# A change to a kernel

A Trainium2 kernel in raw Bass. Each change is traced through the code before it is run; then its result is given, and at the end why.

## The inputs

From the reference program:

~~~python
D_MODEL = 1024
BATCH = 1
SEQ = 256
DEPTH = 1
POOL_WINDOWS = (2, 4, 8, 16)
POOL_GROUPS = 4
POOL_GROUP_DIM = 128
POOL_WIDTH = POOL_GROUPS * POOL_GROUP_DIM
SB_HEADS = 8
SB_HEAD_DIM = 64
SB_WIDTH = SB_HEADS * SB_HEAD_DIM
Q_BLOCK = 128
IN_COLS = POOL_WIDTH + 3 * SB_WIDTH + 2 * D_MODEL
N_EXPERTS = 32
TOP_K = 4
D_EXPERT = D_MODEL
SWIGLU_LIMIT = 7.0
SWIGLU_ALPHA = 1.702
EXPERT_BLOCK = 256
EPS = 1e-6
kernel_name = "hybrid_pool_stickbreaking_moe_block"
_drawn_inputs = setup_inputs
def setup_inputs(seed: int = 0) -> dict:
    key = jax.random.key(seed)
    ks = jax.random.split(key, 20)
    f32 = jnp.float32
    nrm = lambda k, shape, fan_in: jax.random.normal(k, shape, f32) * (fan_in ** -0.5)
    L = DEPTH
    return {
        "x": jax.random.normal(ks[0], (BATCH, SEQ, D_MODEL), f32),
        "norm1_g": 1.0 + 0.05 * jax.random.normal(ks[1], (L, D_MODEL), f32),
        "w_in": nrm(ks[2], (L, D_MODEL, IN_COLS), D_MODEL),
        "q_norm_g": 1.0 + 0.05 * jax.random.normal(ks[3], (L, SB_HEAD_DIM), f32),
        "k_norm_g": 1.0 + 0.05 * jax.random.normal(ks[4], (L, SB_HEAD_DIM), f32),
        "w_pool_grp": nrm(ks[5], (L, POOL_GROUPS, POOL_GROUP_DIM, POOL_GROUP_DIM), POOL_GROUP_DIM),
        "pool_scale": 1.0 + 0.1 * jax.random.normal(ks[6], (L, POOL_WIDTH), f32),
        "w_pool_up": nrm(ks[7], (L, POOL_WIDTH, D_MODEL), POOL_WIDTH),
        "w_attn_up": nrm(ks[8], (L, SB_WIDTH, D_MODEL), SB_WIDTH),
        "w_out": nrm(ks[9], (L, D_MODEL, D_MODEL), D_MODEL),
        "norm2_g": 1.0 + 0.05 * jax.random.normal(ks[10], (L, D_MODEL), f32),
        "w_router": nrm(ks[11], (L, D_MODEL, N_EXPERTS), D_MODEL),
        "b_router": 0.01 * jax.random.normal(ks[12], (L, N_EXPERTS), f32),
        "w_gate_up": nrm(ks[13], (L, N_EXPERTS, D_MODEL, 2 * D_EXPERT), D_MODEL),
        "b_gate_up": 0.01 * jax.random.normal(ks[14], (L, N_EXPERTS, 2 * D_EXPERT), f32),
        "w_down": nrm(ks[15], (L, N_EXPERTS, D_EXPERT, D_MODEL), D_EXPERT),
        "b_down": 0.01 * jax.random.normal(ks[16], (L, N_EXPERTS, D_MODEL), f32),
    }
def setup_inputs(seed=0):
    import zlib
    import numpy as np
    out = dict(_drawn_inputs(seed))
    spreads = {}
    factors = {'b_router': 3.474, 'b_gate_up': 8.0, 'b_down': 8.0, 'q_norm_g': 3.04}
    for name, (base, spread) in spreads.items():
        noise = np.random.default_rng([zlib.crc32(name.encode()), seed]).standard_normal(out[name].shape)
        drawn = base * np.exp(spread * noise) if base else spread * noise
        out[name] = __import__('jax').numpy.asarray(drawn.astype(out[name].dtype))
    for name, factor in factors.items():
        out[name] = (out[name] * factor).astype(out[name].dtype)
    return out
~~~

## The kernel

This version passes the check below. Parts that the changes do not touch are left out, as marked.

~~~python
from contextlib import ExitStack
import concourse.bass as bass
from concourse import mybir
P = 128
ALU = mybir.AluOpType
ACT = mybir.ActivationFunctionType
F32 = mybir.dt.float32
F32R = mybir.dt.float32r
BF16 = mybir.dt.bfloat16
I32 = mybir.dt.int32
U32 = mybir.dt.uint32
AX_X = mybir.AxisListType.X
WINDOWS = (2, 4, 8, 16)
TOP_K = 4
LIMIT = 7.0
ALPHA = 1.702
EPS = 1e-6
FAR = 1000.0
MASKED = -1.0e30
def hybrid_block_kernel(nc, x, norm1_g, w_in, q_norm_g, k_norm_g, w_pool_grp, pool_scale, w_pool_up,
                        w_attn_up, w_out, norm2_g, w_router, b_router, w_gate_up, b_gate_up, w_down,
                        b_down, out):
    D = x.shape[2]
    S = x.shape[1]
    T = S // P
    KD = D // P
    E = w_router.shape[2]
    HD = q_norm_g.shape[1]
    HEADS = w_attn_up.shape[1] // HD
    PAIRS = HEADS // 2
    G = len(WINDOWS)
    BLK = 512
    FH = D // 2
    SLOTS = 64
    MAX_OVER = S * TOP_K // SLOTS
    ITEMS = E + MAX_OVER
    COLS = ITEMS + 2
    NSLOT = 2 * KD
    NDOWN = KD // 2
    PAD = max(WINDOWS)
    EARLY = 5
    assert T == 2 and D == 1024 and HD == 64 and HEADS == 8 and G == 4 and E == 32
    x_t = x[0].rearrange("(t p) d -> p t d", p=P)
    out_t = out[0].rearrange("(t p) d -> t p d", p=P)
    w_in_b = w_in[0].rearrange("(k p) (b n) -> b p k n", p=P, n=BLK)
    with ExitStack() as ctx:
        def sb(name, shape, dt=F32):
            return ctx.enter_context(nc.sbuf_tensor(name, shape, dt))
        def sem(name):
            return ctx.enter_context(nc.semaphore(name))
# ... lines 51 to 55 left out
        area_m = sb("area_m", [P, 7360])
        bias_up = sb("bias_up", [3 * E, 2 * D], BF16)
        bias_down = sb("bias_down", [3 * E, D], BF16)
# ... lines 59 to 65 left out
        tiny = sb("tiny", [P, 64])
# ... lines 67 to 70 left out
        item_table = sb("item_table", [1, COLS + 2], I32)
        def carve(area, lo, *dims, dt=F32):
            n = 1
            for d in dims:
                n *= d
            words = n if dt in (F32, I32, U32) else n // 2
            v = area[:, lo:lo + words]
            if dt != F32:
                v = v.bitcast(dt)
            if len(dims) == 2:
                v = v.rearrange("p (a b) -> p a b", b=dims[1])
            if len(dims) == 3:
                v = v.rearrange("p (a b c) -> p a b c", b=dims[1], c=dims[2])
            return v
        NRAW, NHI, BW = 5, 2, KD * BLK
        HI_AT, PR_AT = 6, 5
        def buffer(name, at, dt):
            return nc.alloc_sbuf_tensor_at(name, [P, BW], dt, offset=ring_at + at * BW * 4)
        raw = [buffer(f"raw{j}", j, F32) for j in range(NRAW)]
# ... lines 90 to 94 left out
        mix_f = mix_in[:].rearrange("p a b c n -> p (a b) (c n)").bitcast(F32)
        scratch = down_ring[:].rearrange("p a b c -> p (a b c)")
        x_sb = carve(area_x, 0, T, D)
        act_f = act_in[:].rearrange("p a k n -> p a (k n)").bitcast(F32)
        hT = carve(scratch, 0, KD, S)
        kz = carve(scratch, 4096, HEADS, S)
        xn = carve(scratch, 4096, T, D)
        x1 = carve(scratch, 4096, T, D)
        squares = carve(scratch, 6144, 2, BLK)
        soft = carve(scratch, 6144, 2, 384)
        spos = carve(scratch, 6912, 2, 384)
        rest = carve(scratch, 2048, T, D)
        UW = PAD + S
        uT = carve(area_m, 0, G, UW)
        rows = carve(area_m, 0, P)
        mid_part = carve(area_m, 0, 2 * D, dt=BF16)[0:E]
        qn = carve(area_m, 1088, T, BLK)
        kn = carve(area_m, 2176, T, BLK)
        sumA = carve(area_m, 1088, G, UW)
        sumB = carve(area_m, 2176, G, UW)
        gate_p = carve(area_m, 1088, KD, S)
        stage_up = carve(area_m, 3264, 2 * D)[0:E]
        vn = carve(area_m, 3264, T, BLK)
        qT = carve(area_m, 4288, PAIRS, S)
        stage_down = carve(area_m, 5312, D)[0:E]
        attn_prob = carve(area_m, 5312, 2, 384)
        gate_a = carve(area_m, 5312, KD, S)
        grp_w = carve(area_m, 6336, G, P)
        from_key = carve(area_m, 6848, P)
        minus = carve(area_m, 6976, P)
        ident_bf = carve(area_m, 7104, P, dt=BF16)
        mask_bf = carve(area_m, 7168, P, dt=BF16)
        inv_count = carve(area_m, 7232, G, PAD)
        parts = carve(area_m, 0, T, 3 * D, dt=BF16)
        hT_items = carve(area_m, 3072, KD, P)
        y_pair = carve(area_m, 4096, D)
        place_T = carve(area_m, 5120, T, P)
# ... lines 132 to 156 left out
        glu = carve(area_x, 0, FH)
        lin = carve(area_x, 512, FH)
        sig = carve(area_x, 1024, FH)
        actT = carve(area_x, 1536, FH // P, P)
        bank = [ctx.enter_context(nc.psum_tensor(f"bank{i}", [P, 512], F32)) for i in range(8)]
        acc, (glu_b, lin_b, y_b, t_b) = bank[0:4], bank[4:8]
        s_x, s_small, s_rw = sem("x_loaded"), sem("small_loaded"), sem("gains_loaded")
        s_bias = sem("biases_loaded")
        BLOCKS = ["q", "k", "v", "u", "gp0", "gp1", "pool_up", "ga0", "ga1", "attn_up", "out0", "out1"]
        s_load = {n: sem(f"{n}_loaded") for n in BLOCKS}
        s_hi, s_lo = sem("first_parts_done"), sem("rests_done")
        s_unit, s_ev, s_ga = sem("unit_done"), sem("unit_evacuated"), sem("attn_gate_ready")
        s_sigp, s_half, s_mf, s_mhi = sem("pool_gate_ready"), sem("mix_hi"), sem("merged_sum"), sem("merged_hi")
        s_const = sem("constants_done")
        s_pool = sem("pool_order")
        s_dve, s_dve2 = sem("dve_order"), sem("dve_loop_order")
        s_act = sem("act_order")
        s_sumsq, s_mean, s_rstd = sem("sumsq_done"), sem("mean_done"), sem("rstd_done")
        s_xn, s_xT, s_hTh, s_hT = sem("xn_ready"), sem("x_transposed"), sem("hT_hi"), sem("hT_ready")
        s_rows, s_cols = sem("rows_transposed"), sem("cols_ready")
        s_proj = sem("projected")
# ... lines 178 to 180 left out
        s_z, s_ln, s_sp = sem("scores_done"), sem("ln_done"), sem("softplus_done")
        s_acc, s_prob, s_o = sem("logprob_done"), sem("prob_done"), sem("attn_done")
        s_oh, s_oT, s_mrg = sem("attnT_hi"), sem("attnT_ready"), sem("merged_ready")
        s_wo, s_x1, s_hn = sem("out_proj_done"), sem("x1_ready"), sem("hn_ready")
        s_hnT, s_hT2, s_hT3 = sem("x1_transposed"), sem("router_in_by_dve"), sem("router_in_by_act")
        s_lgT, s_lgTs, s_lg = sem("logitsT_done"), sem("logitsT_ready"), sem("logits_done")
        s_soft, s_softe = sem("softmax_in"), sem("softmax_exp")
        s_sel, s_cnt = sem("selection_ready"), sem("ranks_done")
        s_p1, s_rest, s_parts = sem("part_cast"), sem("rest_ready"), sem("parts_ready")
        s_tab, s_tabv = sem("table_matmuls"), sem("table_steps")
        s_bready = sem("biases_split")
        s_table, s_ids = sem("pairs_counted"), sem("experts_listed")
        s_sela, s_selb = sem("selector_a_ready"), sem("selector_b_ready")
        s_gl = [sem(f"gate_loaded{i}") for i in range(NSLOT)]
        s_dl = [sem(f"down_loaded{i}") for i in range(NDOWN)]
        s_gu, s_du = sem("gate_slots_used"), sem("down_slots_used")
        s_sr, s_glu, s_sig = sem("swiglu_read"), sem("glu_ready"), sem("sigmoid_ready")
# ... lines 198 to 206 left out
        NROWS = ROW_K + 1
        UNITS = [("u", 0), ("u", 1), ("gp0", 0), ("gp0", 1), ("mix", 0), ("mix", 1), ("gp1", 0), ("gp1", 1)] \
            + [("pool_up", j) for j in range(4)] + [("ga0", 0), ("ga0", 1), ("ga1", 0), ("ga1", 1)] \
            + [("attn_up", j) for j in range(4)]
        STEP = {0: 0, 1: 1, 2: 2, 3: 3, 6: 4, 7: 5}
        def used(b):
            return {0: (s_proj, 2), 1: (s_proj, 4), 2: (s_proj, 6), 3: (s_unit, 2), 4: (s_unit, 4), 5: (s_unit, 8),
                    6: (s_unit, 12), 7: (s_unit, 14), 8: (s_unit, 16), 9: (s_unit, 20), 10: (s_wo, 2),
                    11: (s_wo, 4)}[b]
        SPLIT_AT = {2: 5, 4: 6, 8: 7, 12: 8, 14: 9, 16: 10}
        def pieces(b):
            n = 4 if b == 0 else 2
            before = 0 if b == 0 else 4 + 2 * (b - 1)
            return [(i * BW // n, BW // n, before + i + 1) for i in range(n)]
        def unit_wait(eng, n):
            if UNITS[n][0].startswith("ga"):
                eng.wait_ge(s_ga, n - 11)
            else:
                eng.wait_ge(s_ev, n + 1 if n < 12 else n - 3)
        def head_bank(h):
            return 2 * (h // 2 % 3) + h % 2
        SLOT = ((4, 5, 6, 7, 8, 9, 10, 11), (0, 1, 12, 13, 2, 3, 14, 15))
        @block.sync
        def _(sp):
            sp.dma_start(x_sb, x_t).then_inc(s_x, 16)
            def load_block(b):
                n = BLOCKS[b]
                if b >= NRAW:
                    sp.wait_ge(*used(b - NRAW))
                if n in col_of:
                    src = w_in_b[col_of[n]]
                elif n.startswith("out"):
                    src = w_out[0].rearrange("(k p) (b n) -> b p k n", p=P, n=BLK)[int(n[3])]
                else:
                    src = {"pool_up": w_pool_up, "attn_up": w_attn_up}[n][0].rearrange("(k p) n -> p k n", p=P)
                sp.dma_start(raw[b % NRAW][:].rearrange("p (k n) -> p k n", n=src.shape[2]), src) \
                  .then_inc(s_load[n], 16)
            for r, src in ((ROW_G1, norm1_g), (ROW_G2, norm2_g), (ROW_PS, pool_scale)):
                n = src.shape[1] // P
                sp.dma_start(rows[r:r + n, :], src[0].rearrange("(k p) -> k p", p=P)).then_inc(s_rw, 16)
            load_block(0)
            sp.dma_start(grp_w, w_pool_grp[0].rearrange("g c d -> c g d")).then_inc(s_small, 16)
            sp.dma_start(stage_up, b_gate_up[0]).then_inc(s_bias, 16)
            sp.dma_start(stage_down, b_down[0]).then_inc(s_bias, 16)
            for b in range(1, NRAW):
                load_block(b)
            sp.dma_start(router_w[:], w_router[0].rearrange("(k p) e -> p k e", p=P)).then_inc(s_small, 16)
            sp.dma_start(router_b[:], b_router[0:1, :].to_broadcast([P, E])).then_inc(s_small, 16)
            for b in range(NRAW, len(BLOCKS)):
                load_block(b)
            def load_gate(e, half, c):
                s = SLOT[half][c]
                sp.dma_start(gate_ring[:, s, :], w_gate_up[0, e, c * P:(c + 1) * P, :]).then_inc(s_gl[s], 16)
            def load_gate_at(e, half, c):
                s = SLOT[half][c]
                sp.dma_start(gate_ring[:, s, :],
                             w_gate_up[0, bass.ds(e, 1), c * P:(c + 1) * P, :].rearrange("a p n -> (a p) n")) \
                  .then_inc(s_gl[s], 16)
            def load_down(e, c):
                sp.dma_start(down_ring[:, c], w_down[0, e, 2 * c * P:2 * (c + 1) * P, :]
                             .rearrange("(k p) n -> p k n", p=P)).then_inc(s_dl[c], 16)
            def down_src(e, c):
                return w_down[0, bass.ds(e, 1), 2 * c * P:2 * (c + 1) * P, :] \
                    .rearrange("a (k p) n -> p (a k) n", p=P)
            for c in range(KD):
                if c % 2 == 0:
                    sp.wait_ge(*used((7, 8, 9, 9)[c // 2]))
                load_gate(0, 0, c)
            for c in range(KD):
                if c % 4 == 0:
                    sp.wait_ge(*used((10, 11)[c // 4]))
# ... lines 278 to 282 left out
            with sp.Fori(1, EARLY) as i:
                for half in range(2):
                    for c in range(KD):
                        sp.wait_ge(s_gu, (i - 1) * (2 * KD) + (half * KD + c + 1))
                        load_gate_at(2 * i + half, half, c)
                    for c in range(NDOWN):
# ... lines 289 to 295 left out
            with sp.Fori(EARLY, pairs) as i:
                for half in range(2):
                    e = sp.value_load(item_table[0:1, bass.ds(2 * i + half, 1)], min_val=0, max_val=E - 1)
                    for c in range(KD):
                        sp.wait_ge(s_gu, (i - 1) * (2 * KD) + (half * KD + c + 1))
                        load_gate_at(e, half, c)
                    for c in range(NDOWN):
# ... lines 303 to 311 left out
        def _(pool):
            order = [0]
            def link(ins):
                order[0] += 1
                ins.then_inc(s_pool, 1)
                pool.wait_ge(s_pool, order[0])
            consts = [0]
            def const(ins):
                consts[0] += 1
                ins.then_inc(s_const, 1)
                pool.wait_ge(s_const, consts[0])
            def select(view, compare, fill, mult=1, step=-1, base=0, n=P):
                return nc.gpsimd.affine_select(out=view, in_=view, compare_op=compare, fill=fill, base=base,
                                               pattern=[[step, n]], channel_multiplier=mult)
            def power(dst, src, n):
                return nc.gpsimd.tensor_tensor(dst, src, tiny[:, 62:63].to_broadcast([P, n]), ALU.pow)
            link(nc.gpsimd.memset(ident[:], 0.0))
            const(select(ident[:], ALU.not_equal, 1.0))
            link(nc.gpsimd.memset(tiny[:, 62:63], -0.5))
            pool.wait_ge(s_mean, 1)
            power(tiny[:, 4:6], tiny[:, 2:4], T).then_inc(s_rstd, 1)
            pool.wait_ge(s_rstd, 1)
            link(nc.gpsimd.memset(mask_bf, 0.0))
# ... lines 335 to 358 left out
            pool.wait_ge(s_mean, 4)
            power(tiny[:, 4:6], tiny[:, 2:4], T).then_inc(s_rstd, 1)
            pool.wait_ge(s_rstd, 4)
            pool.wait_ge(s_wo, 2 * T)
# ... lines 363 to 372 left out
            for t in range(T):
                pool.wait_ge(s_p1, T + t + 1)
                nc.gpsimd.tensor_tensor(parts[:, t, 2 * D:3 * D], rest[:, t], parts[:, t, D:2 * D], ALU.subtract) \
                    .then_inc(s_parts, 1)
                pool.wait_ge(s_parts, t + 1)
        N_CONST = 17
        @block.scalar
        def _(act):
            for r, src in ((ROW_Q, q_norm_g), (ROW_K, k_norm_g)):
                for half in range(2):
                    act.dma_start(rows[r:r + 1, half * HD:(half + 1) * HD], src).then_inc(s_rw, 16)
            act.wait_ge(s_x, 16)
            for t in range(T):
                last = nc.scalar.activation(hT.rearrange("p a b -> p (a b)")[:, t * D:(t + 1) * D], x_sb[:, t],
                                            ACT.Square, accum_out=tiny[:, t:t + 1])
            last.then_inc(s_sumsq, 1)
            def split(b):
                if b >= NHI:
                    act.wait_ge(*used(b - NHI))
                act.wait_ge(s_load[BLOCKS[b]], 16)
                for lo, n, _ in pieces(b):
                    nc.scalar.activation(w_hi[b % NHI][:, lo:lo + n], raw[b % NRAW][:, lo:lo + n], ACT.Copy) \
                        .then_inc(s_hi, 1)
            act.wait_ge(s_cols, 1)
            act.wait_ge(s_xT, 1)
            act.wait_ge(s_mean, 1)
            for k in range(KD):
                nc.scalar.activation(act_in[:, 0, k, :], bank[k // 2][:, (k % 2) * S:(k % 2 + 1) * S], ACT.Copy,
                                     scale=cols[:, ROW_G1 + k:ROW_G1 + k + 1]).then_inc(s_hTh, 1)
            split(0)
            split(1)
            for n in range(2):
                for t in range(T):
                    act.wait_ge(s_proj, 1 + 2 * n + t)
                    if n:
                        act.wait_ge(s_mean, 2)
                    nc.scalar.activation(squares[:, t], bank[2 * n + t][:], ACT.Square).then_inc(s_sumsq, 1)
                split(2 + n)
            act.wait_ge(s_bready, 1)
            for t in range(T):
                act.wait_ge(s_proj, 5 + t)
                nc.scalar.activation(vn[:, t], bank[4 + t][:], ACT.Copy).then_inc(s_vn, 1)
            split(4)
            for n, (name, j) in enumerate(UNITS):
                if n in SPLIT_AT:
                    split(SPLIT_AT[n])
                t = STEP.get(n, -1)
                if 0 <= t - 1 < PAIRS:
                    for h in (2 * (t - 1), 2 * (t - 1) + 1):
                        act.wait_ge(s_acc, h + 1)
                        if h >= 2:
                            act.wait_ge(s_o, h - 1)
                        nc.scalar.activation(attn_prob[:, h % 2], bank[head_bank(h)][:, 0:384], ACT.Exp) \
                            .then_inc(s_prob, 1)
                if 0 <= t < PAIRS:
                    for h in (2 * t, 2 * t + 1):
                        act.wait_ge(s_z, h + 1)
                        if h >= 2:
                            act.wait_ge(s_sp, h - 1)
                        nc.scalar.activation(soft[:, h % 2], bank[head_bank(h)][:, 0:384], ACT.Abs).then_inc(s_act, 1)
                        act.wait_ge(s_act, 2 * h + 1)
                        nc.scalar.activation(soft[:, h % 2], soft[:, h % 2], ACT.Exp, scale=-1.0).then_inc(s_act, 1)
                        act.wait_ge(s_act, 2 * h + 2)
                        nc.scalar.activation(soft[:, h % 2], soft[:, h % 2], ACT.Ln, bias=1.0).then_inc(s_ln, 1)
                if 0 <= t - 2 < PAIRS:
                    for h in (2 * (t - 2), 2 * (t - 2) + 1):
                        act.wait_ge(s_o, h + 1)
                        r = slice(h % 2 * HD, (h % 2 + 1) * HD)
                        nc.scalar.activation(mix_in[r, 1, 0, h // 2, :], bank[head_bank(h)][r, 0:S], ACT.Copy) \
# ... lines 442 to 500 left out
        def _(dve):
            order = [0]
            def link(ins):
                order[0] += 1
                ins.then_inc(s_dve, 1)
                dve.wait_ge(s_dve, order[0])
            def tt(o, a, b, op):
                return nc.vector.tensor_tensor(o, a, b, op)
            def mean(n, view, width):
                nc.vector.tensor_scalar(view[0], view[1], 1.0 / width, EPS, ALU.mult, ALU.add).then_inc(s_mean, 1)
            for g, w in enumerate(WINDOWS):
# ... lines 512 to 514 left out
                if w < PAD:
                    nc.vector.memset(inv_count[:, g, w:PAD], 1.0 / w)
            link(nc.vector.memset(tiny[:, 63:64], 0.0))
            dve.wait_ge(s_sumsq, 1)
            mean(0, (tiny[:, 2:4], tiny[:, 0:2]), D)
            dve.wait_ge(s_rstd, 1)
            for t in range(T):
                nc.vector.tensor_scalar(xn[:, t], x_sb[:, t], tiny[:, 4 + t:5 + t], None, ALU.mult) \
                    .then_inc(s_xn, 1)
            dve.wait_ge(s_rows, 1)
            nc.vector.tensor_copy(cols[:, 0:NROWS], bank[4][:, 0:NROWS]).then_inc(s_cols, 1)
            dve.wait_ge(s_cols, 1)
            def split(b):
                for lo, n, number in pieces(b):
                    dve.wait_ge(s_hi, number)
                    tt(w_lo[b % NRAW][:, lo:lo + n], raw[b % NRAW][:, lo:lo + n], w_hi_f[b % NHI][:, lo:lo + n],
                       ALU.subtract).then_inc(s_lo, 1)
            for k in range(KD):
                dve.wait_ge(s_hTh, k // 2 * 2 + 2)
                nc.vector.scalar_tensor_tensor(out=act_in[:, 1, k, :], in0=bank[k // 2][:, (k % 2) * S:(k % 2 + 1) * S],
                                               scalar=cols[:, ROW_G1 + k:ROW_G1 + k + 1],
                                               in1=act_f[:, 0, k * S:(k + 1) * S], op0=ALU.mult,
                                               op1=ALU.subtract).then_inc(s_hT, 1)
            split(0)
            split(1)
            dve.wait_ge(s_bias, 32)
            for stage, dst in ((stage_up, bias_up), (stage_down, bias_down)):
                mid = mid_part[:, 0:stage.shape[1]]
                link(nc.vector.tensor_copy(dst[0:E, :], stage))
                link(tt(stage, stage, dst[0:E, :], ALU.subtract))
                link(nc.vector.tensor_copy(mid, stage))
                link(nc.vector.tensor_copy(dst[E:2 * E, :], mid))
                link(tt(stage, stage, mid, ALU.subtract))
                link(nc.vector.tensor_copy(dst[2 * E:3 * E, :], stage))
            nc.vector.memset(tiny[:, 63:64], 0.0).then_inc(s_bready, 1)
            for n, dst in enumerate((qn, kn)):
                v = tiny[:, 16 + 16 * n:32 + 16 * n]
                for t in range(T):
                    dve.wait_ge(s_sumsq, 2 + 2 * n + t)
                    link(nc.vector.tensor_reduce(v[:, t * HEADS:(t + 1) * HEADS],
                                                 squares[:, t].rearrange("p (h d) -> p h d", d=HD), AX_X, ALU.add))
                mean(1 + n, (v, v), HD)
                dve.wait_ge(s_rstd, 2 + n)
                for t in range(T):
# ... lines 559 to 571 left out
            for b in range(2):
                for half in range(2):
                    r = slice(half * HD, (half + 1) * HD)
                    nc.vector.tensor_scalar(kz_v[r, 2 * b:2 * b + 2, half, :],
                                            bank[b][r, :].rearrange("p (a n) -> p a n", n=S),
                                            cols[r, ROW_K:ROW_K + 1], None, ALU.mult).then_inc(s_qk, 1)
            split(4)
            for v in (uT, sumA, sumB):
                link(nc.vector.memset(v[:, :, 0:PAD], 0.0))
            for n, (name, j) in enumerate(UNITS):
                if n in SPLIT_AT:
                    split(SPLIT_AT[n])
                t = STEP.get(n, -1)
                if 0 <= t < PAIRS:
                    for h in (2 * t, 2 * t + 1):
                        dve.wait_ge(s_ln, h + 1)
                        if h >= 2:
                            dve.wait_ge(s_acc, h - 1)
                        nc.vector.scalar_tensor_tensor(out=spos[:, h % 2], in0=bank[head_bank(h)][:, 0:384],
                                                       scalar=0.0, in1=soft[:, h % 2], op0=ALU.max,
                                                       op1=ALU.add).then_inc(s_sp, 1)
                if 0 <= t - 2 < PAIRS:
                    for h in (2 * (t - 2), 2 * (t - 2) + 1):
                        dve.wait_ge(s_oh, h + 1)
                        r = slice(h % 2 * HD, (h % 2 + 1) * HD)
                        tt(mix_in[r, 1, 1, h // 2, :], bank[head_bank(h)][r, 0:S],
                           mix_f[r, 2, h // 2 * S:(h // 2 + 1) * S], ALU.subtract).then_inc(s_oT, 1)
                both = bank[6 + n % 2][:].rearrange("p (a n) -> p a n", n=S)
                if name == "u":
                    dve.wait_ge(s_unit, n + 1)
                    nc.vector.tensor_copy(uT[:, 2 * j:2 * j + 2, PAD:], both).then_inc(s_ev, 1)
                    if j == 1:
# ... lines 604 to 611 left out
                        for g, w in enumerate(WINDOWS):
# ... lines 613 to 616 left out
                            link(tt(uT[:, g, PAD:2 * PAD], s[:, 0:PAD], uT[:, g, PAD:2 * PAD], ALU.subtract))
                        nc.vector.memset(tiny[:, 63:64], 0.0).then_inc(s_dT, 1)
                elif name.startswith("gp"):
                    dve.wait_ge(s_unit, n + 1)
                    k = 4 * int(name[2]) + 2 * j
                    nc.vector.tensor_copy(gate_p[:, k:k + 2, :], both).then_inc(s_ev, 1)
                elif name == "mix":
                    for g in (2 * j, 2 * j + 1):
                        dve.wait_ge(s_half, 2 * j + 2)
                        last = nc.vector.scalar_tensor_tensor(
                            out=mix_in[:, 0, 1, g, :], in0=both[:, g % 2], scalar=cols[:, ROW_PS + g:ROW_PS + g + 1],
                            in1=mix_f[:, 0, g * S:(g + 1) * S], op0=ALU.mult, op1=ALU.subtract)
                    last.then_inc(s_ev, 1)
                elif name == "pool_up":
                    dve.wait_ge(s_sigp, 1)
                    dve.wait_ge(s_unit, n + 1)
                    v = gate_p[:, 2 * j:2 * j + 2, :]
                    tt(v, both, v, ALU.mult).then_inc(s_ev, 1)
                elif name == "attn_up":
                    dve.wait_ge(s_unit, n + 1)
                    dve.wait_ge(s_ga, 4)
                    v, m = gate_a[:, 2 * j:2 * j + 2, :], gate_p[:, 2 * j:2 * j + 2, :]
                    tt(v, both, v, ALU.mult).then_inc(s_ev, 1)
                    dve.wait_ge(s_ev, n - 3)
                    tt(m, m, v, ALU.add).then_inc(s_mf, 1)
                    dve.wait_ge(s_mhi, j + 1)
                    dve.wait_ge(s_mf, j + 1)
                    tt(act_in[:, 1, 2 * j:2 * j + 2, :], m, carve(act_f[:, 0, :], 2 * j * S, 2, S), ALU.subtract) \
                        .then_inc(s_mrg, 1)
            split(11)
# ... lines 647 to 661 left out
            for t in range(T):
                nc.vector.tensor_scalar(rest[:, t], x1[:, t], tiny[:, 4 + t:5 + t], None, ALU.mult).then_inc(s_hn, 1)
            for t in range(T):
                dve.wait_ge(s_hn, t + 1)
                dve.wait_ge(s_p1, t + 1)
                tt(rest[:, t], rest[:, t], parts[:, t, 0:D], ALU.subtract).then_inc(s_rest, 1)
            dve.wait_ge(s_lgT, 1)
            nc.vector.tensor_copy(lgT, bank[4][0:E, 0:S]).then_inc(s_lgTs, 1)
# ... lines 670 to 679 left out
            link(last)
            tt(r_p, r_top, r_top[:, :, 0:1].to_broadcast([P, T, 8]), ALU.subtract).then_inc(s_soft, 1)
            link(nc.vector.tensor_copy(r_idf, r_idx))
            dve.wait_ge(s_const, N_CONST)
# ... lines 684 to 705 left out
            def places(at):
                iota4 = iota64[:].unsqueeze(1).to_broadcast([P, 2, SLOTS])
                for t in range(T):
                    tt(place_bf[:, t].rearrange("p (j s) -> p j s", s=SLOTS), iota4,
                       pos_item[:, t, at].unsqueeze(2).to_broadcast([P, 2, SLOTS]), ALU.is_equal) \
                        .then_inc(s_onehot, 1)
                return at
            def gated(at):
                for t in range(T):
                    last = tt(place_g[:, t].rearrange("p (j s) -> p j s", s=SLOTS),
                              place_bf[:, t].rearrange("p (j s) -> p j s", s=SLOTS),
                              gate_item[:, t, at].unsqueeze(2).to_broadcast([P, 2, SLOTS]), ALU.mult)
                last.then_inc(s_place, 1)
            def selector(half, col, signal):
                nc.vector.tensor_copy(sel_item[:, half, :], item_sel[:, col].to_broadcast([3 * E, SLOTS])) \
                    .then_inc(signal, 1)
            def evacuate_gather(r):
                src = (t_b, y_b)[r][:].rearrange("p (a n) -> p a n", n=P)
                g = cols[:, ROW_G2 + 4 * r:ROW_G2 + 4 * r + 4].unsqueeze(2).to_broadcast([P, 4, P])
                tt(hT_items[:, 4 * r:4 * r + 4, :], src, g, ALU.mult).then_inc(s_gev, 1)
            places(slice(0, 2))
            dve.wait_ge(s_onehot, T)
# ... lines 728 to 753 left out
            link(nc.vector.tensor_scalar(o_blk, o_blk, float(SLOTS), None, ALU.mult))
            nc.vector.tensor_scalar(o_sel[:, 1], o_sel[:, 0], o_e[:, 0:1], None, ALU.mult).then_inc(s_tabv, 1)
            dve.wait_ge(s_gps, 2)
            evacuate_gather(1)
# ... lines 758 to 764 left out
            row = lin_b[0:1, 192:192 + MAX_OVER]
            nc.vector.tensor_scalar(item_table[0:1, E:ITEMS], row, -1.0, None, ALU.mult).then_inc(s_ids, 1)
            nc.vector.memset(tiny[:, 63:64], 0.0).then_inc(s_sr, 1)
            dve.wait_ge(s_table, 1)
            pairs = dve.value_load(item_table[0:1, COLS:COLS + 1], min_val=E // 2, max_val=ITEMS // 2)
            with dve.Fori(0, pairs) as i:
                for half in range(2):
                    n1 = 2 * i + (half + 1)
                    dve.wait_ge(s_gu, n1 * KD)
                    nc.vector.tensor_scalar(glu, glu_b[:], LIMIT, None, ALU.min).then_inc(s_glu, 1)
                    nc.vector.tensor_scalar(lin, lin_b[:], LIMIT, -LIMIT, ALU.min, ALU.max).then_inc(s_sr, 1)
                    dve.wait_ge(s_glu, n1)
                    dve.wait_ge(s_sr, n1 + 1)
# ... lines 778 to 783 left out
                    dve.wait_ge(s_sig, n1)
                    tt(lin, lin, sig, ALU.mult).then_inc(s_actr, 1)
                    if half == 1:
                        dve.wait_ge(s_gps, 2 * i + 4)
# ... lines 788 to 803 left out
        def _(pe):
            def mm(o, lhsT, rhs, start):
                return nc.tensor.matmul(o, lhsT, rhs, start=start, stop=True, skip_group_check=True)
            pe.wait_ge(s_const, 1)
            pe.wait_ge(s_rw, 16 * 7)
            nc.tensor.transpose(bank[4][:, 0:NROWS], rows[0:NROWS], ident[0:NROWS, 0:NROWS]).then_inc(s_rows, 1)
            pe.wait_ge(s_xn, T)
# ... lines 811 to 815 left out
            def mm3(o, stat, mov, start):
                mm(o, stat[0], mov[0], start)
                mm(o, stat[0], mov[1], False)
                return mm(o, stat[1], mov[0], False)
            def weights(b, k, width, cols_at, n):
                at = k * width + cols_at
                return w_hi[b % NHI][:, at:at + n], w_lo[b % NRAW][:, at:at + n]
            def acts(k, cols_at=0, n=S):
                return act_in[:, 0, k, cols_at:cols_at + n], act_in[:, 1, k, cols_at:cols_at + n]
            def wait_split(b, k, width):
                for lo, _, number in pieces(b):
                    if lo == k * width:
                        pe.wait_ge(s_lo, number)
            def project(b, name):
                for t in range(T):
                    for k in range(KD):
                        if t == 0:
                            wait_split(b, k, BLK)
                            if b == 0:
                                pe.wait_ge(s_hT, k + 1)
                        last = mm3(bank[2 * b + t][:], acts(k, t * P, P), weights(b, k, BLK, 0, BLK), k == 0)
                    last.then_inc(s_proj, 1)
            def transposed(src, b, count):
                pe.wait_ge(s_qkn, count)
                for a in range(PAIRS):
                    for t in range(T):
                        last = nc.tensor.transpose(
                            bank[b + a // 2][:, (a % 2) * S + t * P:(a % 2) * S + (t + 1) * P],
                            src[:, t, a * P:(a + 1) * P], ident[:])
                last.then_inc(s_tr, 1)
            project(0, "q")
# ... lines 847 to 850 left out
            pe.wait_ge(s_const, 7)
            pe.wait_ge(s_qk, 6)
            pe.wait_ge(s_vn, T)
            for n, (name, j) in enumerate(UNITS):
                t = STEP.get(n, -1)
                if 0 <= t - 2 < PAIRS:
                    for h in (2 * (t - 2), 2 * (t - 2) + 1):
                        pe.wait_ge(s_prob, h + 1)
                        half = h % 2
                        o = bank[head_bank(h)][half * HD:(half + 1) * HD, :]
                        mm(o[:, 0:S], vn[:, 0, h * HD:(h + 1) * HD], attn_prob[:, half, 0:S], True)
                        mm(o[:, P:S], vn[:, 1, h * HD:(h + 1) * HD], attn_prob[:, half, S:S + P], False) \
                            .then_inc(s_o, 1)
                if 0 <= t - 1 < PAIRS:
                    for h in (2 * (t - 1), 2 * (t - 1) + 1):
                        pe.wait_ge(s_sp, h + 1)
                        o, s = bank[head_bank(h)], spos[:, h % 2]
                        mm(o[:, 0:S + P], from_key, s, False)
                        mm(o[:, P:S], minus, s[:, S:S + P], False).then_inc(s_acc, 1)
                if 0 <= t < PAIRS:
                    if t >= 3:
                        pe.wait_ge(s_oT, 2 * (t - 3) + 2)
                    for h in (2 * t, 2 * t + 1):
# ... lines 874 to 876 left out
                        mm(o[:, 0:P], ident_bf, mask_bf, False)
                        mm(o[:, S:S + P], ident_bf, mask_bf, False).then_inc(s_z, 1)
                if n >= 2:
                    unit_wait(pe, n - 2)
                o = bank[6 + n % 2]
                for half in range(2):
                    dst = o[:, half * S:(half + 1) * S]
                    if name == "mix":
                        if n == 4 and half == 0:
                            pe.wait_ge(s_dT, 1)
                            pe.wait_ge(s_small, 16 * 3)
                        last = mm(dst, grp_w[:, 2 * j + half, :], uT[:, 2 * j + half, PAD:], half == 0)
                        continue
                    b = BLOCKS.index(name)
                    if name in ("pool_up", "attn_up"):
                        which = name == "attn_up"
                        if j == 0 and half == 0:
                            pe.wait_ge(s_oT, HEADS) if which else unit_wait(pe, 5)
                        for k in range(G):
                            if j == 0 and half == 0:
# ... lines 897 to 940 left out
            mm(bank[6][:, E:2 * E], ones_bf[:], r_sel[:, 0], False)
            mm(bank[6][:, E:2 * E], below_bf[:], r_sel[:, 1], False).then_inc(s_cnt, 1)
            for t in range(T):
                last = mm(lin_b[0:E, 0:MAX_OVER], r_sel[:, t], ones_bf[:, 0:MAX_OVER], t == 0)
            last.then_inc(s_tab, 1)
            def gather(r):
                o = (t_b, y_b)[r]
                for k in range(4 * r, 4 * r + 4):
                    for t in range(T):
                        for part in range(3):
                            last = mm(o[:, (k % 4) * P:(k % 4 + 1) * P],
                                      parts[:, t, part * D + k * P:part * D + (k + 1) * P], place_bf[:, t, :],
                                      k == 4 * r and t == 0 and part == 0)
                last.then_inc(s_gps, 1)
# ... lines 955 to 962 left out
            mm(lin_b[0:1, 128:129], o_neg[:, 0:1], o_cnt[:, 0:1], True)
            mm(lin_b[0:E, 64:64 + MAX_OVER], below_bf[0:E, 0:E], o_cbf, False).then_inc(s_tab, 1)
            gather(1)
            pe.wait_ge(s_tabv, 2)
            for t in range(T):
# ... lines 968 to 970 left out
                mm(glu_b[:, (T + t) * MAX_OVER:(T + t + 1) * MAX_OVER], o_T[:, T + t, :], o_sel[:, 0], False)
            mm(lin_b[0:1, 192:192 + MAX_OVER], o_neg[:, 0:1], o_sel[:, 1], True).then_inc(s_tab, 1)
            def combine():
                for t in range(T):
                    for n in range(2):
                        yield mm(acc[2 * t + n][:], place_T[:, t, :], y_pair[:, n * FH:(n + 1) * FH], False)
# ... lines 977 to 1040 left out
_INS = ["x", "norm1_g", "w_in", "q_norm_g", "k_norm_g", "w_pool_grp", "pool_scale", "w_pool_up", "w_attn_up",
        "w_out", "norm2_g", "w_router", "b_router", "w_gate_up", "b_gate_up", "w_down", "b_down"]
def kernel(**inputs):
# ... lines 1044 to 1049 left out
    for name in _INS:
        a = _np.ascontiguousarray(inputs[name])
        arrays[f"in_{name}_dram"] = a
        args.append(nc.dram_tensor(f"in_{name}_dram", a.shape, _mybir.dt.from_np(a.dtype),
                                   kind="ExternalInput").ap())
    out = nc.dram_tensor("out_0_dram", inputs["x"].shape, _mybir.dt.float32, kind="ExternalOutput").ap()
# ... lines 1056 to 1059 left out
~~~

## The check

Each version is built for the chip and then run in the instruction-level simulator with its race detector on. The run must end, and the outputs must be finite and agree with the reference within bounds. A version can fail by a data race, a semaphore race, a deadlock, NaN or inf, wrong values, a read of memory that it has not written, or a refusal by the build. The simulator fills memory that was never written with NaN and refuses most reads of bytes that still belong to an earlier tile.

## Change 1, to the kernel above

~~~diff
--- before.py
+++ after.py
@@ -103,6 +103,7 @@
         squares = carve(scratch, 6144, 2, BLK)
         soft = carve(scratch, 6144, 2, 384)
         spos = carve(scratch, 6912, 2, 384)
+        stage_down = carve(scratch, 6144, D)[0:E]
         rest = carve(scratch, 2048, T, D)
         UW = PAD + S
         uT = carve(area_m, 0, G, UW)
@@ -113,10 +114,9 @@
         sumA = carve(area_m, 1088, G, UW)
         sumB = carve(area_m, 2176, G, UW)
         gate_p = carve(area_m, 1088, KD, S)
-        stage_up = carve(area_m, 3264, 2 * D)[0:E]
         vn = carve(area_m, 3264, T, BLK)
         qT = carve(area_m, 4288, PAIRS, S)
-        stage_down = carve(area_m, 5312, D)[0:E]
+        stage_up = carve(area_m, 3264, 2 * D)[0:E]
         attn_prob = carve(area_m, 5312, 2, 384)
         gate_a = carve(area_m, 5312, KD, S)
         grp_w = carve(area_m, 6336, G, P)
@@ -160,10 +160,12 @@
         actT = carve(area_x, 1536, FH // P, P)
         bank = [ctx.enter_context(nc.psum_tensor(f"bank{i}", [P, 512], F32)) for i in range(8)]
         acc, (glu_b, lin_b, y_b, t_b) = bank[0:4], bank[4:8]
-        s_x, s_small, s_rw = sem("x_loaded"), sem("small_loaded"), sem("gains_loaded")
+        s_x = [sem(f"x_loaded{t}") for t in range(T)]
+        s_small, s_rw = sem("small_loaded"), sem("gains_loaded")
         s_bias = sem("biases_loaded")
         BLOCKS = ["q", "k", "v", "u", "gp0", "gp1", "pool_up", "ga0", "ga1", "attn_up", "out0", "out1"]
         s_load = {n: sem(f"{n}_loaded") for n in BLOCKS}
+        s_q2 = sem("q_second_half_loaded")
         s_hi, s_lo = sem("first_parts_done"), sem("rests_done")
         s_unit, s_ev, s_ga = sem("unit_done"), sem("unit_evacuated"), sem("attn_gate_ready")
         s_sigp, s_half, s_mf, s_mhi = sem("pool_gate_ready"), sem("mix_hi"), sem("merged_sum"), sem("merged_hi")
@@ -188,7 +190,6 @@
         s_sel, s_cnt = sem("selection_ready"), sem("ranks_done")
         s_p1, s_rest, s_parts = sem("part_cast"), sem("rest_ready"), sem("parts_ready")
         s_tab, s_tabv = sem("table_matmuls"), sem("table_steps")
-        s_bready = sem("biases_split")
         s_table, s_ids = sem("pairs_counted"), sem("experts_listed")
         s_sela, s_selb = sem("selector_a_ready"), sem("selector_b_ready")
         s_gl = [sem(f"gate_loaded{i}") for i in range(NSLOT)]
@@ -228,7 +229,8 @@
         SLOT = ((4, 5, 6, 7, 8, 9, 10, 11), (0, 1, 12, 13, 2, 3, 14, 15))
         @block.sync
         def _(sp):
-            sp.dma_start(x_sb, x_t).then_inc(s_x, 16)
+            for t in range(T):
+                sp.dma_start(x_sb[:, t], x_t[:, t]).then_inc(s_x[t], 16)
             def load_block(b):
                 n = BLOCKS[b]
                 if b >= NRAW:
@@ -239,15 +241,17 @@
                     src = w_out[0].rearrange("(k p) (b n) -> b p k n", p=P, n=BLK)[int(n[3])]
                 else:
                     src = {"pool_up": w_pool_up, "attn_up": w_attn_up}[n][0].rearrange("(k p) n -> p k n", p=P)
-                sp.dma_start(raw[b % NRAW][:].rearrange("p (k n) -> p k n", n=src.shape[2]), src) \
-                  .then_inc(s_load[n], 16)
+                dst = raw[b % NRAW][:].rearrange("p (k n) -> p k n", n=src.shape[2])
+                if b == 0:
+                    for half, loaded in ((slice(0, KD // 2), s_load[n]), (slice(KD // 2, KD), s_q2)):
+                        sp.dma_start(dst[:, half, :], src[:, half, :]).then_inc(loaded, 16)
+                else:
+                    sp.dma_start(dst, src).then_inc(s_load[n], 16)
             for r, src in ((ROW_G1, norm1_g), (ROW_G2, norm2_g), (ROW_PS, pool_scale)):
                 n = src.shape[1] // P
                 sp.dma_start(rows[r:r + n, :], src[0].rearrange("(k p) -> k p", p=P)).then_inc(s_rw, 16)
             load_block(0)
             sp.dma_start(grp_w, w_pool_grp[0].rearrange("g c d -> c g d")).then_inc(s_small, 16)
-            sp.dma_start(stage_up, b_gate_up[0]).then_inc(s_bias, 16)
-            sp.dma_start(stage_down, b_down[0]).then_inc(s_bias, 16)
             for b in range(1, NRAW):
                 load_block(b)
             sp.dma_start(router_w[:], w_router[0].rearrange("(k p) e -> p k e", p=P)).then_inc(s_small, 16)
@@ -268,6 +272,9 @@
             def down_src(e, c):
                 return w_down[0, bass.ds(e, 1), 2 * c * P:2 * (c + 1) * P, :] \
                     .rearrange("a (k p) n -> p (a k) n", p=P)
+            sp.wait_ge(s_o, HEADS)
+            sp.dma_start(stage_up, b_gate_up[0]).then_inc(s_bias, 16)
+            sp.dma_start(stage_down, b_down[0]).then_inc(s_bias, 16)
             for c in range(KD):
                 if c % 2 == 0:
                     sp.wait_ge(*used((7, 8, 9, 9)[c // 2]))
@@ -381,25 +388,28 @@
             for r, src in ((ROW_Q, q_norm_g), (ROW_K, k_norm_g)):
                 for half in range(2):
                     act.dma_start(rows[r:r + 1, half * HD:(half + 1) * HD], src).then_inc(s_rw, 16)
-            act.wait_ge(s_x, 16)
-            for t in range(T):
+            for t in range(T):
+                act.wait_ge(s_x[t], 16)
                 last = nc.scalar.activation(hT.rearrange("p a b -> p (a b)")[:, t * D:(t + 1) * D], x_sb[:, t],
                                             ACT.Square, accum_out=tiny[:, t:t + 1])
             last.then_inc(s_sumsq, 1)
-            def split(b):
+            def split(b, which=slice(0, None)):
                 if b >= NHI:
                     act.wait_ge(*used(b - NHI))
-                act.wait_ge(s_load[BLOCKS[b]], 16)
-                for lo, n, _ in pieces(b):
+                for lo, n, number in pieces(b)[which]:
+                    act.wait_ge(s_q2 if b == 0 and number > 2 else s_load[BLOCKS[b]], 16)
                     nc.scalar.activation(w_hi[b % NHI][:, lo:lo + n], raw[b % NRAW][:, lo:lo + n], ACT.Copy) \
                         .then_inc(s_hi, 1)
+            split(0, slice(0, 2))
             act.wait_ge(s_cols, 1)
             act.wait_ge(s_xT, 1)
             act.wait_ge(s_mean, 1)
             for k in range(KD):
+                if k == KD // 2:
+                    split(0, slice(2, 3))
                 nc.scalar.activation(act_in[:, 0, k, :], bank[k // 2][:, (k % 2) * S:(k % 2 + 1) * S], ACT.Copy,
                                      scale=cols[:, ROW_G1 + k:ROW_G1 + k + 1]).then_inc(s_hTh, 1)
-            split(0)
+            split(0, slice(3, 4))
             split(1)
             for n in range(2):
                 for t in range(T):
@@ -408,7 +418,6 @@
                         act.wait_ge(s_mean, 2)
                     nc.scalar.activation(squares[:, t], bank[2 * n + t][:], ACT.Square).then_inc(s_sumsq, 1)
                 split(2 + n)
-            act.wait_ge(s_bready, 1)
             for t in range(T):
                 act.wait_ge(s_proj, 5 + t)
                 nc.scalar.activation(vn[:, t], bank[4 + t][:], ACT.Copy).then_inc(s_vn, 1)
@@ -524,29 +533,22 @@
             dve.wait_ge(s_rows, 1)
             nc.vector.tensor_copy(cols[:, 0:NROWS], bank[4][:, 0:NROWS]).then_inc(s_cols, 1)
             dve.wait_ge(s_cols, 1)
-            def split(b):
-                for lo, n, number in pieces(b):
+            def split(b, which=slice(0, None)):
+                for lo, n, number in pieces(b)[which]:
                     dve.wait_ge(s_hi, number)
                     tt(w_lo[b % NRAW][:, lo:lo + n], raw[b % NRAW][:, lo:lo + n], w_hi_f[b % NHI][:, lo:lo + n],
                        ALU.subtract).then_inc(s_lo, 1)
+            split(0, slice(0, 2))
             for k in range(KD):
+                if k == KD // 2:
+                    split(0, slice(2, 3))
                 dve.wait_ge(s_hTh, k // 2 * 2 + 2)
                 nc.vector.scalar_tensor_tensor(out=act_in[:, 1, k, :], in0=bank[k // 2][:, (k % 2) * S:(k % 2 + 1) * S],
                                                scalar=cols[:, ROW_G1 + k:ROW_G1 + k + 1],
                                                in1=act_f[:, 0, k * S:(k + 1) * S], op0=ALU.mult,
                                                op1=ALU.subtract).then_inc(s_hT, 1)
-            split(0)
+            split(0, slice(3, 4))
             split(1)
-            dve.wait_ge(s_bias, 32)
-            for stage, dst in ((stage_up, bias_up), (stage_down, bias_down)):
-                mid = mid_part[:, 0:stage.shape[1]]
-                link(nc.vector.tensor_copy(dst[0:E, :], stage))
-                link(tt(stage, stage, dst[0:E, :], ALU.subtract))
-                link(nc.vector.tensor_copy(mid, stage))
-                link(nc.vector.tensor_copy(dst[E:2 * E, :], mid))
-                link(tt(stage, stage, mid, ALU.subtract))
-                link(nc.vector.tensor_copy(dst[2 * E:3 * E, :], stage))
-            nc.vector.memset(tiny[:, 63:64], 0.0).then_inc(s_bready, 1)
             for n, dst in enumerate((qn, kn)):
                 v = tiny[:, 16 + 16 * n:32 + 16 * n]
                 for t in range(T):
@@ -578,6 +580,19 @@
             split(4)
             for v in (uT, sumA, sumB):
                 link(nc.vector.memset(v[:, :, 0:PAD], 0.0))
+            def bias_step(step):
+                for stage, dst in ((stage_up, bias_up), (stage_down, bias_down)):
+                    mid = mid_part[:, 0:stage.shape[1]]
+                    if step == 0:
+                        link(nc.vector.tensor_copy(dst[0:E, :], stage))
+                    elif step == 1:
+                        link(tt(stage, stage, dst[0:E, :], ALU.subtract))
+                    elif step == 2:
+                        link(nc.vector.tensor_copy(mid, stage))
+                        link(tt(stage, stage, mid, ALU.subtract))
+                        link(nc.vector.tensor_copy(dst[E:2 * E, :], mid))
+                    else:
+                        link(nc.vector.tensor_copy(dst[2 * E:3 * E, :], stage))
             for n, (name, j) in enumerate(UNITS):
                 if n in SPLIT_AT:
                     split(SPLIT_AT[n])
@@ -632,6 +647,10 @@
                     dve.wait_ge(s_unit, n + 1)
                     v = gate_p[:, 2 * j:2 * j + 2, :]
                     tt(v, both, v, ALU.mult).then_inc(s_ev, 1)
+                elif name.startswith("ga"):
+                    if n == 12:
+                        dve.wait_ge(s_bias, 32)
+                    bias_step(n - 12)
                 elif name == "attn_up":
                     dve.wait_ge(s_unit, n + 1)
                     dve.wait_ge(s_ga, 4)
@@ -832,7 +851,7 @@
                         if t == 0:
                             wait_split(b, k, BLK)
                             if b == 0:
-                                pe.wait_ge(s_hT, k + 1)
+                                pe.wait_ge(s_hT, max(k + 1, 2))
                         last = mm3(bank[2 * b + t][:], acts(k, t * P, P), weights(b, k, BLK, 0, BLK), k == 0)
                     last.then_inc(s_proj, 1)
             def transposed(src, b, count):
@@ -854,13 +873,15 @@
             for n, (name, j) in enumerate(UNITS):
                 t = STEP.get(n, -1)
                 if 0 <= t - 2 < PAIRS:
-                    for h in (2 * (t - 2), 2 * (t - 2) + 1):
-                        pe.wait_ge(s_prob, h + 1)
-                        half = h % 2
-                        o = bank[head_bank(h)][half * HD:(half + 1) * HD, :]
-                        mm(o[:, 0:S], vn[:, 0, h * HD:(h + 1) * HD], attn_prob[:, half, 0:S], True)
-                        mm(o[:, P:S], vn[:, 1, h * HD:(h + 1) * HD], attn_prob[:, half, S:S + P], False) \
-                            .then_inc(s_o, 1)
+                    pe.wait_ge(s_prob, 2 * (t - 2) + 2)
+                    for key in range(T):
+                        for half in range(2):
+                            h = 2 * (t - 2) + half
+                            o = bank[head_bank(h)][half * HD:(half + 1) * HD, :]
+                            last = mm(o[:, key * P:S], vn[:, key, h * HD:(h + 1) * HD],
+                                      attn_prob[:, half, key * S:(key + 1) * S - key * P], key == 0)
+                            if key == T - 1:
+                                last.then_inc(s_o, 1)
                 if 0 <= t - 1 < PAIRS:
                     for h in (2 * (t - 1), 2 * (t - 1) + 1):
                         pe.wait_ge(s_sp, h + 1)
~~~

### Trace

1. Hunks in order.
- `stage_down` moves from `area_m` 5312 to `scratch` 6144..7168, partitions 0..31. The `stage_up` line moves but keeps 3264..5312.
- `s_x` becomes one semaphore per t, `s_q2` is new, `s_bready` goes.
- SP: x loads in two DMAs, block 0 in two halves, and the bias DMAs move behind `sp.wait_ge(s_o, HEADS)`.
- ACT: Square waits per t, `split(0)` is cut into three calls, the `s_bready` wait goes.
- DVE: the same cut; the bias block becomes `bias_step(0..3)` in units 12..15.
- PE: `max(k + 1, 2)` on `s_hT`; attention loops key outside, half inside.

2. x load. The DMA for t adds 16 to `s_x[t]`, and ACT waits `s_x[t]` 16 before reading `x_sb[:, t]`. Each semaphore carries one DMA, so 16 means all landed. DVE reads `x_sb` after `s_rstd`, which follows `s_mean`, which follows `s_sumsq`, which follows both Squares. Closed for the printed readers.

3. Block 0 halves. BW is 8*512 = 4096. `pieces(0)` gives (0,1024,1), (1024,1024,2), (2048,1024,3), (3072,1024,4). The first DMA covers k 0..3, words 0..2047, on `s_load["q"]`; the second covers 2048..4095 on `s_q2`. ACT waits `s_q2` when `number > 2`. Pieces and halves agree.

4. Splits between engines. ACT order: pieces 1,2; `act_in` k 0..3 (`s_hTh` 4); piece 3; k 4..7 (`s_hTh` 8); piece 4. DVE order: pieces 1,2 (`s_hi` 1,2); hT k 0..3 (`s_hTh` 2,2,4,4); piece 3 (`s_hi` 3); k 4..7 (6,6,8,8); piece 4. Each wait is met by an ACT instruction that waits on nothing later of DVE. `s_cols` and the xn writes precede DVE's first split. No cycle; counts stay 1..4, then 5 for block 1.

5. Can PE now overwrite bank 0 while the transposed x is still read there? Earlier, the block 0 remainders came after all of hT; now `s_lo` 1 can arrive before any hT. Bank 0 holds k = 0 and 1. PE at t = 0, k = 0 waits `s_hT` 2, after DVE read both halves, and DVE's `s_hTh` 2 covers ACT's two reads. At k = 7 it waits `s_hT` 8, so bank 1 is free before t = 1. The changed wait closes this one. `wait_split` fires at k = 0, 2, 4, 6 with `s_lo` 1..4.

6. Attention matmuls. For key 0 the slice is `attn_prob[:, half, 0:256]` into `o[:, 0:256]`; for key 1, (2*256 - 128) = 384, so 256:384 into `o[:, 128:256]`. Widths match. Heads of a pair use banks `2*(h//2%3)+h%2`, two different banks, so the interleaved `start=True` clears neither sum; the Trainium skill's PSUM page limits the clearing to one bank by the quadrants written.

7. Does waiting both probabilities first cause a cycle? At t = 2, PE needs `s_prob` 2. ACT gave those at step 1 for h = 0 and 1, with no `s_o` wait since h < 2. At t = 3, PE needs `s_prob` 4; ACT's h = 2 and 3 at step 2 need `s_o` 1 and 2, given by PE at step 2. At t = 5, PE needs 8; ACT's h = 6, 7 at step 4 need `s_o` 5 and 6, from PE's step 4. It advances. Each `s_o` increment sits on key 1 of its own head, so a half is overwritten only after both its reads. ACT's evacuation touches the finished head's bank alone.

8. Bias DMA destinations after `s_o` 8. `stage_up` covers `vn` (3264..4288) and `qT` (4288..5312). The last `vn` read carries `s_o` 8; scores reading `qT` were issued earlier on PE, where matmuls complete in program order per the Trainium skill's TensorE page. `sumB` ends at 2176+4*272 = 3264 and `gate_p` at 3136: no overlap. `stage_down` covers `soft` (6144..6912) and part of `spos`. The chain `s_sp`, `s_acc`, `s_prob`, `s_o` puts all their accesses before. `squares` belongs to the q and k norms, long done.

9. Could SP starve? Before the bias DMAs SP issues `load_block(11)`, which waits `used(6)` = `s_unit` 12. PE's unit 11 needs `s_ev` 10, from DVE at unit 9. DVE blocks on `s_bias` 32 only at unit 12, after `split(8)`, whose ACT half needs `s_unit` 12 too. Unit 13 needs `s_ev` 12, given at unit 11. `split(9)` at unit 14 needs `s_unit` 14, so PE's units 12 and 13 must run: blocks 7 and 8 are split before DVE's bias wait or with it. Nothing there waits on a bias step. `s_bias` 32 counts both DMAs fully.

10. Bias arithmetic. Unit 12 rounds, 13 subtracts, 14 does mid, subtract, copy of mid, 15 the last part. Every instruction is linked. Old order copied mid before the second subtraction; both only read mid. Two-input operands all start at partition 0. `mid_part` is words 0..1024, over `uT` (0..1088). Last `uT` reads are the mix matmuls, units 4 and 5; DVE at pool_up waited `s_unit` 9 and more before unit 14. Ordered.

11. What overwrites the staging too early? `gate_a` (5312..7360) would have met the old `stage_down` place, but no longer does. Down loads into `scratch` are partly left out; the printed SP code before them waits `used(9)` = `s_unit` 20 and `used(11)` = `s_wo` 4. Unit 19 waits `s_ev` 14, given by DVE at unit 17, after the step of unit 15 completed through its link. `xn`/`x1` and `kz` end at 6144, `rest` at 4096. `parts` over mid comes after DVE's x1 work. Printed waits order all of these.

12. Removed `s_bready`. It kept ACT's `vn` write off `stage_up`; `stage_up` is now loaded after vn's last use. Its other effect, biases ready for PE, is carried by `s_ev` in units 18 and 19, before the expert phase. Further users of `s_x` or `s_bready` in left-out lines cannot be seen.

13. Weighing. No printed fault was met. The riskiest new access is the bias DMA into `soft`/`spos` and `vn`/`qT`, closed by `sp.wait_ge(s_o, HEADS)`; next is PE's early write of bank 0, closed by `max(k + 1, 2)`. The forecast is a pass.

Verdict before the run: it passes the check (chance of passing: 87 in 100).

### Result

The version passed the check.

## Why change 1 passed

A near version failed with a semaphore race:

~~~text
SemaphoreRace: Activation (I-689) waits for semaphore $100 x_loaded >= 16, which can be met by SP (I-66) (incremented it to 16) and also by SP (I-67) (incremented it to 32): on hardware the wait may pass after either.
~~~

From that version to this one (the hunks that bear on the fault; one other is left out):

~~~diff
--- before.py
+++ after.py
@@ -161,8 +161,10 @@
         bank = [ctx.enter_context(nc.psum_tensor(f"bank{i}", [P, 512], F32)) for i in range(8)]
         acc, (glu_b, lin_b, y_b, t_b) = bank[0:4], bank[4:8]
-        s_x, s_small, s_rw = sem("x_loaded"), sem("small_loaded"), sem("gains_loaded")
+        s_x = [sem(f"x_loaded{t}") for t in range(T)]
+        s_small, s_rw = sem("small_loaded"), sem("gains_loaded")
         s_bias = sem("biases_loaded")
         BLOCKS = ["q", "k", "v", "u", "gp0", "gp1", "pool_up", "ga0", "ga1", "attn_up", "out0", "out1"]
         s_load = {n: sem(f"{n}_loaded") for n in BLOCKS}
+        s_q2 = sem("q_second_half_loaded")
         s_hi, s_lo = sem("first_parts_done"), sem("rests_done")
         s_unit, s_ev, s_ga = sem("unit_done"), sem("unit_evacuated"), sem("attn_gate_ready")
@@ -230,5 +231,5 @@
         def _(sp):
             for t in range(T):
-                sp.dma_start(x_sb[:, t], x_t[:, t]).then_inc(s_x, 16)
+                sp.dma_start(x_sb[:, t], x_t[:, t]).then_inc(s_x[t], 16)
             def load_block(b):
                 n = BLOCKS[b]
@@ -243,6 +244,6 @@
                 dst = raw[b % NRAW][:].rearrange("p (k n) -> p k n", n=src.shape[2])
                 if b == 0:
-                    for half in (slice(0, KD // 2), slice(KD // 2, KD)):
-                        sp.dma_start(dst[:, half, :], src[:, half, :]).then_inc(s_load[n], 16)
+                    for half, loaded in ((slice(0, KD // 2), s_load[n]), (slice(KD // 2, KD), s_q2)):
+                        sp.dma_start(dst[:, half, :], src[:, half, :]).then_inc(loaded, 16)
                 else:
                     sp.dma_start(dst, src).then_inc(s_load[n], 16)
@@ -389,5 +390,5 @@
                     act.dma_start(rows[r:r + 1, half * HD:(half + 1) * HD], src).then_inc(s_rw, 16)
             for t in range(T):
-                act.wait_ge(s_x, 16 * (t + 1))
+                act.wait_ge(s_x[t], 16)
                 last = nc.scalar.activation(hT.rearrange("p a b -> p (a b)")[:, t * D:(t + 1) * D], x_sb[:, t],
                                             ACT.Square, accum_out=tiny[:, t:t + 1])
@@ -397,5 +398,5 @@
                     act.wait_ge(*used(b - NHI))
                 for lo, n, number in pieces(b)[which]:
-                    act.wait_ge(s_load[BLOCKS[b]], 32 if b == 0 and number > 2 else 16)
+                    act.wait_ge(s_q2 if b == 0 and number > 2 else s_load[BLOCKS[b]], 16)
                     nc.scalar.activation(w_hi[b % NHI][:, lo:lo + n], raw[b % NRAW][:, lo:lo + n], ACT.Copy) \
                         .then_inc(s_hi, 1)
@@ -851,5 +852,5 @@
                             wait_split(b, k, BLK)
                             if b == 0:
-                                pe.wait_ge(s_hT, k + 1)
+                                pe.wait_ge(s_hT, max(k + 1, 2))
                         last = mm3(bank[2 * b + t][:], acts(k, t * P, P), weights(b, k, BLK, 0, BLK), k == 0)
                     last.then_inc(s_proj, 1)
~~~

The place where it could most easily have broken is the x load. It became two DMAs, and ACT now starts its Square on token tile 0 before tile 1 has landed. In the near version both DMAs incremented one semaphore, and ACT waited `act.wait_ge(s_x, 16 * (t + 1))`. The message names that: a wait for `x_loaded >= 16` "can be met by SP (I-66) ... and also by SP (I-67)". The Trainium skill's DMA page gives the rule: the engines of a DMA finish independently, so with two DMAs in flight on one semaphore the second's early increments can fill the count before the first has landed. Here `s_x = [sem(f"x_loaded{t}") for t in range(T)]` with `act.wait_ge(s_x[t], 16)` gives each DMA its own count.

The near version had the same form on block 0's halves (`s_load[n]` at 16 and 32), which `s_q2` separates; its message names only x.

The near version also waited `pe.wait_ge(s_hT, k + 1)`. At k = 0 that is 1, while bank 0 still held the transposed x for k = 1, and `split(0, slice(0, 2))` now lets `s_lo` arrive before hT is done. `max(k + 1, 2)` closes this; the message does not report that fault, so a race there is likely but not run.

On a chip. No chip run of this version is shown, and a pass in the simulator leaves that open.

The trace in hindsight. The forecast was right. Step 2 decided it ("Each semaphore carries one DMA, so 16 means all landed"); step 3 closed the block halves and step 5 the bank 0 overwrite.

Step 10's "both only read mid" holds: the second subtraction writes `stage` and the copy writes `dst[E:2 * E, :]`, so neither writes mid.

Step 11 rested partly on left-out down loads, and step 12 on left-out users of `s_x` and `s_bready`; the pass settles these for the simulator alone.

To carry over. When one DMA is split into several so that a consumer can start on the first part, check that each part has its own semaphore, or that the later part's increments are ordered after the wait or after the earlier part's, since otherwise a lower threshold on a shared one can be met by the later part's increments.
